# A change to a kernel

A Trainium2 kernel in raw Bass. Each change is traced through the code before it is run; then its result is given, and at the end why.

## The inputs

From the reference program:

~~~python
D_MODEL = 1024
BATCH = 1
SEQ = 256
DEPTH = 1
HEAD_DIM = 64
N_HEADS = D_MODEL // HEAD_DIM
N_HEADS_SB = N_HEADS // 2
N_HEADS_DIL = N_HEADS - N_HEADS_SB
D_SB = N_HEADS_SB * HEAD_DIM
D_DIL = N_HEADS_DIL * HEAD_DIM
DIL_PATTERNS = ((128, 1), (512, 4), (2048, 16))
BLOCK = 128
N_BUCKETS = 32
MAX_DISTANCE = 2048
N_EXPERTS = 16
N_GROUPS = 4
EXPERTS_PER_GROUP = N_EXPERTS // N_GROUPS
TOP_K = 2
D_FF_EXPERT = 1024
ALPHA = (2.0 * DEPTH) ** 0.25
BETA = (8.0 * DEPTH) ** -0.25
LN_EPS = 1e-5
NEG_INF = -1e30
CTX_LEN = 256
GRID_W = 64
N_RET_HEADS = 4
RET_QK_DIM = 256
RET_V_DIM = 512
RET_CHUNK = 128
N_MLA_HEADS = 8
MLA_Q_RANK = 384
MLA_KV_RANK = 256
MLA_QK_NOPE = 128
MLA_QK_ROPE = 64
MLA_V_DIM = 128
Q_BLOCK = 128
N_EXPERTS_2 = 32
TOP_K_2 = 4
D_FF_EXPERT_2 = D_MODEL
SWIGLU_LIMIT = 7.0
SWIGLU_ALPHA = 1.702
MOE_BLOCK = 128
ROPE_BASE = 10000.0
EPS = 1e-6
_drawn_inputs = setup_inputs
def setup_inputs(seed=0):
    out = dict(first_inputs(seed))
    for name, value in second_inputs(seed + 1).items():
        if name != "x":
            out[name + "_2"] = value
    return out
def setup_inputs(seed=0):
    import zlib
    import numpy as np
    out = dict(_drawn_inputs(seed))
    spreads = {}
    factors = {'b_router': 5.929,
     'norm1_g_2': 7.927,
     'norm2_g_2': 3.806,
     'ada_b_2': 3.651,
     'mla_q_norm_g_2': 8.0,
     'mla_w_uq_2': 3.077,
     'mla_kv_norm_g_2': 8.0,
     'router_b_2': 6.555,
     'exp_b_gu_2': 22.782,
     'exp_b_down_2': 64.0,
     'final_norm_g_2': 8.149}
    for name, (base, spread) in spreads.items():
        noise = np.random.default_rng([zlib.crc32(name.encode()), seed]).standard_normal(out[name].shape)
        drawn = base * np.exp(spread * noise) if base else spread * noise
        out[name] = __import__('jax').numpy.asarray(drawn.astype(out[name].dtype))
    for name, factor in factors.items():
        out[name] = (out[name] * factor).astype(out[name].dtype)
    return out
~~~

## The kernel

This version passes the check below. Parts that the changes do not touch are left out, as marked.

~~~python
import math
from contextlib import ExitStack
import numpy as np
import concourse.bass as bass
from concourse import mybir
F32 = mybir.dt.float32
I32 = mybir.dt.int32
ALU = mybir.AluOpType
ACT = mybir.ActivationFunctionType
AX_X = mybir.AxisListType.X
P = 128
T = 256
# ... lines 13 to 17 left out
SLOTS = 6
SLOT = 4096
BUF = 2048
CAP = 64
FF = 1024
# ... lines 23 to 30 left out
RH, RQK, RV = 4, 256, 512
MH, QR, KVR, NOPE, ROPE, MV = 8, 384, 256, 128, 64, 128
# ... lines 33 to 35 left out
DVE_STAGES = (
# ... lines 37 to 43 left out
VEC = {}
# ... lines 45 to 50 left out
def shape_constants():
# ... lines 52 to 86 left out
    where, at = {}, 0
# ... lines 88 to 91 left out
CONSTS, CAT = shape_constants()
def two_block_kernel(nc, a, consts, bias_rows, mod_rows, out):
    with ExitStack() as ctx:
# ... lines 95 to 97 left out
        def S(name):
            if name not in sems:
                sems[name] = ctx.enter_context(nc.semaphore(name))
            return sems[name]
# ... lines 102 to 105 left out
        ring = sb("ring", SLOTS * SLOT)
# ... lines 107 to 129 left out
        banks = [ctx.enter_context(nc.psum_tensor(f"bank{i}", [P, 512], F32)) for i in range(8)]
        def C(name, rows=P):
            lo, hi = CAT[name]
            return cst[0:rows, lo:hi]
        def B(i, cols=BUF, at=0):
            return pool[:, i * BUF + at:i * BUF + at + cols]
        def slot(phase, n):
            at = PLACE[phase][n % len(PLACE[phase])]
# ... lines 138 to 141 left out
        ident, ones, before, suffix, flip = C("ident"), C("ones"), C("before"), C("suffix"), C("flip")
# ... lines 143 to 157 left out
        ln2 = B(1).rearrange("p (w d) -> p w d", w=2)
# ... lines 159 to 165 left out
        xg_rows_of = {"m1": B(8, 512, 1536), "m2": B(5, 512)}
        early_rk = pool[:, 6 * BUF:8 * BUF].rearrange("p (k f) -> p k f", k=KC)
# ... lines 168 to 171 left out
        latT = B(1).rearrange("p (k t) -> p k t", k=KC)
        ctxT = B(2).rearrange("p (k t) -> p k t", k=KC)
# ... lines 174 to 180 stand in the diff
        dec2 = B(3, 1024, 1024).rearrange("p (j t) -> p j t", j=4)
        ret = ring[:, 3 * SLOT:4 * SLOT].rearrange("p (t c) -> p t c", t=TC)
# ... lines 183 to 185 left out
        retT = pool[:, 7 * BUF:9 * BUF].rearrange("p (c t) -> p c t", c=16)
# ... lines 187 to 198 left out
        knT = [w.rearrange("p (h t) -> p h t", h=MH) for w in (B(9), ring[:, SLOT:SLOT + BUF])]
        mv = [w.rearrange("p (j c) -> p j c", j=2) for w in (B(10), B(3))]
# ... lines 201 to 270 left out
        def moe_units(m, e):
            if m == "m1":
                cut = [(w, 512, i) for w in (a["w_gate"][0], a["w_up"][0], a["w_down"][0]) for i in range(2)]
            else:
# ... lines 275 to 280 stand in the diff
        PLACE = {"a": (0, 1, 2, 3, 4, 5), "m1": (4, 5, 0, 2, 3, 1), "b": (4, 5, 0, 2), "m2": (3, 1, 5, 0, 2, 4)}
        BEFORE = {"a": {}, "m1": {j: ("a", len(units_a) - 6 + at) for j, at in enumerate((0, 1, 2, 4, 5, 3))},
                  "b": {n: ("m1", n) for n in range(4)},
                  "m2": {0: ("rows", 0), 1: ("rows", 1), **{j: ("b", len(units_b) - 6 + j) for j in range(2, SLOTS)}}}
        SPLITS = (5, 9)
        def zero_rows(m):
            return y_slot if m == "m1" else hid
        def scratch_of(m):
            return B(8) if m == "m1" else B(9)
        def rt_logits(m):
            return scratch_of(m)[:, 1024:1024 + TC * MOE[m][0]]
        def route_parts(m):
            E, NB = MOE[m]
            at = 0
# ... lines 295 to 299 left out
        tiles, uses, turn = {}, [0] * 8, [0]
# ... lines 301 to 309 left out
        def filled(ins, name):
            ins.then_inc(S(f"bank_full{tiles[name][0]}"), 1)
        def tile(eng, name):
            bank, use = tiles[name]
            eng.wait_ge(S(f"bank_full{bank}"), use + 1)
            return banks[bank]
        unit_done, counted = {}, {"a": 0, "b": 0}
        def multiplied(phase, n, by):
            if by in tiles:
                unit_done[phase, n] = (S(f"bank_full{tiles[by][0]}"), tiles[by][1] + 1)
            else:
                counted[phase] += 1
                by.then_inc(S(f"{phase}_used"), 1)
                unit_done[phase, n] = (S(f"{phase}_used"), counted[phase])
        def freed(ins, name):
            ins.then_inc(S(f"bank_free{tiles[name][0]}"), 1)
        block = ctx.enter_context(nc.Block())
        @block.tensor
        def _(pe):
            mm = nc.tensor.matmul
            tp = nc.tensor.transpose
            def landed(phase, n):
                slots = len(PLACE[phase])
                first = 16 if (phase, n % slots) == ("b", 3) else 0
                pe.wait_ge(S(f"{phase}_full{n % slots}"), first + 16 * (n // slots + 1))
# ... lines 335 to 363 left out
            def down_proj(name, phase, n0, units, srcT, turned, among=8):
                ps = {(t, f): open_tile(pe, (name, t, f), among=among) for t in range(TC) for f in range(2)}
                for u in range(units):
# ... lines 367 to 369 left out
                    for k in range(4):
                        kk = 4 * u + k
# ... lines 372 to 378 left out
            def half_proj(name, phase, n0, srcT, t, u, fs, ks, last=False):
                landed(phase, n0 + u)
                w = part(phase, n0 + u, 4, 1024)
                for k in ks:
                    kk = 4 * u + k
# ... lines 384 to 472 left out
            def sb_suffix(p):
                pe.wait_ge(S("sb_softplus"), p + 1)
                for j, h in enumerate((2 * p, 2 * p + 1)):
                    sp = sb_work[:, p % 2, 2, j * 384:(j + 1) * 384]
# ... lines 477 to 552 left out
                ps = open_tile(pe, ("knc", hp), bank=bank)
# ... lines 554 to 561 left out
                ps = open_tile(pe, ("mvc", t, g), bank=bank)
# ... lines 563 to 569 left out
            def logits(m, srcT, t, w, gs=(0, 1)):
                E, _ = MOE[m]
                ps = banks[tiles[m, "logits", t][0]]
# ... lines 573 to 655 left out
            def context_rk(mp_, bank):
                pe.wait_ge(S("ld_ctx"), 32)
                ps = open_tile(pe, (("kc", 0), mp_), bank=bank)
                for c in range(2):
                    for k in range(KC):
                        i = mm(ps[:, c * T:(c + 1) * T], early_rk[:, k, (2 * mp_ + c) * P:(2 * mp_ + c + 1) * P],
                               ctxT[:, k, :], start=(k == 0), stop=(k == KC - 1))
                filled(i, (("kc", 0), mp_))
            def moe(m, src):
                E, NB = MOE[m]
                sel, gate, posm, nb, selT, gateT, bsel, rnd = route_parts(m)
# ... lines 667 to 673 stand in the diff
                    for t in range(TC):
                        for f in range(2):
                            i = mm(XG[half[f], :], pick[:, t, :], src[:, t, f * 512:(f + 1) * 512], start=(t == 0), stop=(t == TC - 1))
                    i.then_inc(S(f"{m}_rowed"), 1)
                def turn_gathered():
                    for c in range(4):
                        i = tp(XG[:, c * P:(c + 1) * P], xg_rows[:, c * P:(c + 1) * P], ident)
                    i.then_inc(S(f"{m}_gathered"), 1)
                def biases():
                    for w, dst in ((0, G), (1, U)):
                        for f in range(2):
# ... lines 685 to 695 stand in the diff
                    for w, dst in ((0, G), (1, U)):
                        for k in range(2):
                            for f in range(2):
                                at = w * FF + f * 512
                                i = mm(dst[half[f], :], chunks[2 * j + k], weights[j][:, k, at:at + 512],
                                       start=False, stop=(j == 3 and k == 1))
                    i.then_inc(S(f"{m}_used"), 1)
                def scatter(last=False):
                    for t in range(TC):
                        for f in range(2):
                            i = mm(Y[t, f][:, :], put[half[f], t * P:(t + 1) * P], y_slot[half[f], :],
                                   start=False, stop=last, skip_group_check=True)
                            if last:
                                filled(i, (m, "Y", t, f))
                    if not last:
                        i.then_inc(S(f"{m}_scattered"), 1)
                def turn_hidden():
                    for c in range(4):
                        i = tp(DN[:, c * P:(c + 1) * P], hid[:, c * P:(c + 1) * P], ident)
                    i.then_inc(S(f"{m}_turned"), 1)
                def turn_put():
                    for t in range(TC):
                        i = tp(XG[:, t * P:(t + 1) * P], pick_g[:, t, :, :], ident)
                    i.then_inc(S(f"{m}_put_ps"), 1)
                token_chunks, hid_chunks = ([w[:, c * P + f * CAP:c * P + (f + 1) * CAP] for f in range(2) for c in range(4)]
# ... lines 721 to 730 stand in the diff
                mm(ps[0:E, 2 * E:2 * E + 1], sel[:, 0:E], ones[:, 0:1], start=True, stop=False)
                mm(ps[0:E, 2 * E:2 * E + 1], sel[:, E:2 * E], ones[:, 0:1], start=False, stop=True)
                mm(ps[:, 0:E], before, sel[:, 0:E], start=True, stop=True)
                mm(ps[:, E:2 * E], ones, sel[:, 0:E], start=True, stop=False)
# ... lines 735 to 740 stand in the diff
                    start_sums(m)
# ... lines 742 to 744 left out
                gather()
# ... lines 746 to 754 left out
                turn_gathered()
                for b in (1, 2):
                    pe.wait_ge(S(f"bank_free{b}"), uses[b])
                keep_warm(G, 3)
                if biased:
                    pe.wait_ge(S("ld_moe_bias"), 48)
# ... lines 761 to 768 stand in the diff
                mm(ps[0:1, 2 * TC * NB + NB:2 * TC * NB + NB + 1], nb, ones[0:E, 0:1], start=True, stop=True)
                for t in range(TC):
                    mm(ps[:, t * NB:(t + 1) * NB], selT[:, t * P:(t + 1) * P], bsel, start=True, stop=False)
                    mm(ps[:, t * NB:(t + 1) * NB], ones[0:E, :], rnd, start=False, stop=True)
# ... lines 773 to 780 stand in the diff
                def first_block():
                    pe.wait_ge(S(f"{m}_pick"), 2)
                    gather()
                    pe.wait_ge(S(f"{m}_y_slot"), 1)
                    pe.wait_ge(S(f"{m}_put"), 1)
                    if biased:
                        scatter()
# ... lines 788 to 790 left out
                    turn_hidden()
                    pe.wait_ge(S(f"{m}_rows"), 2)
# ... lines 793 to 800 stand in the diff
                    pe.wait_ge(S(f"{m}_pick_g"), 1)
# ... lines 802 to 809 stand in the diff
                        pe.wait_ge(S(f"{m}_put"), i + 1)
                        scatter()
                        pe.wait_ge(S(f"{m}_pick"), i + 2)
# ... lines 813 to 821 stand in the diff
                        for j in (4, 5):
                            pe.wait_ge(full[j], 16 * i + 16)
                            product(DN, hid_chunks, j)
                        pe.wait_ge(S(f"{m}_pick_g"), i + 1)
                        pe.wait_ge(S(f"{m}_xgT"), i + 2)
                        turn_put()
# ... lines 828 to 843 stand in the diff
                pe.wait_ge(S(f"{m}_put"), n)
                scatter()
                pe.wait_ge(S(f"{m}_pick_g"), n)
                turn_put()
                pe.wait_ge(S(f"{m}_hid"), n + 1)
                turn_hidden()
                pe.wait_ge(S(f"{m}_hidT"), n)
                for j in (4, 5):
                    pe.wait_ge(full[j], 16 * n)
                    product(DN, hid_chunks, j)
                pe.wait_ge(S(f"{m}_y_slot"), n + 1)
                pe.wait_ge(S(f"{m}_put"), n + 1)
                scatter(last=True)
                turn[0] += -turn[0] % 8
            for t in range(TC):
# ... lines 859 to 861 left out
                open_tile(pe, ("m1", "logits", t), bank=t)
                for g in range(2):
                    pe.wait_ge(S("nT_ready"), 2 * t + g + 1)
                    logits("m1", nT, t, rw1, gs=(g,))
                if t == 0:
# ... lines 867 to 872 stand in the diff
                    for g in range(2):
# ... lines 874 to 891 left out
                ps = open_tile(pe, (("kc", 1), mp_))
# ... lines 893 to 911 left out
            transposes("rkT", rk_rows, 4)
            pe.wait_ge(S("rotated"), 8)
            transposes("rqT", rq_rows, 4)
# ... lines 915 to 918 left out
            pe.wait_ge(S("rkT_ready"), 8)
            pe.wait_ge(S("rqT_ready"), 4)
            def scores(h):
                for jp in range(2):
# ... lines 923 to 930 stand in the diff
            for h in range(RH):
# ... lines 932 to 984 left out
            unit_done["rows", 0] = (S(f"bank_full{tiles['retT', 7][0]}"), tiles["retT", 7][1] + 1)
# ... lines 986 to 1021 left out
                    ps = open_tile(pe, ("mv", t, g))
# ... lines 1023 to 1042 left out
            def mla_logits(p):
                hp, t = p // TC, p % TC
                ps = [open_tile(pe, ("s", 2 * p + e)) for e in range(2)]
                for e in range(2):
                    half = slice(e * ROPE, (e + 1) * ROPE)
# ... lines 1048 to 1060 left out
            def mla_values(hp):
                pe.wait_ge(S("mpT_ready"), 2 * TC * (hp + 1))
# ... lines 1063 to 1088 left out
            unit_done["rows", 1] = (S(f"bank_full{tiles['mo', MH - 1][0]}"), tiles["mo", MH - 1][1] + 1)
# ... lines 1090 to 1134 left out
        def _(sp):
            def stream(phase, units, free):
                slots = len(PLACE[phase])
                for n, (src, k, f) in enumerate(units):
                    if n >= slots:
                        sp.wait_ge(*unit_done[phase, n - slots])
                    elif free:
                        sp.wait_ge(*free[BEFORE[phase][n][1]])
                    dst = part(phase, n, k, f)
                    if phase == "a" and n == 0:
                        dst, src = dst[:, :, T:], cols(a["w_in"][0], T, T)
                    sp.dma_start(dst, src).then_inc(S(f"{phase}_full{n % slots}"), 16)
                    if phase == "a" and n == 1:
                        sp.dma_start(cst[:, P:], consts[:, P:]).then_inc(S("ld_const"), 16)
                    if phase == "a" and n == 2:
                        sp.dma_start(ctx_rows, a["ctx_2"][0].rearrange("(t p) d -> p t d", p=P)).then_inc(S("ld_ctx"), 16)
            def experts(m):
                E, NB = MOE[m]
                for j, src in enumerate(moe_units(m, 0)):
                    if m == "m1" and j == SLOTS - 1:
                        sp.wait_ge(S("nT_ready"), 4)
                        sp.wait_ge(S("m1_rows_made"), TC + 1)
# ... lines 1157 to 1168 stand in the diff
                        sp.dma_start(moe_slot(m, j), src).then_inc(S(f"{m}_full{j}"), 16)
                return [(S(f"{m}_used"), SLOTS * n + j + 1) for j in range(SLOTS)]
            sp.dma_start(cst[:, 0:P], consts[:, 0:P]).then_inc(S("ld_ident"), 16)
            for t in range(TC):
                sp.dma_start(x_rows[:, t, :], a["x"][0, t * P:(t + 1) * P, :]).then_inc(S(("ld_x", "stored")[t]), 16)
            sp.dma_start(part("a", 0, KC, 512)[:, :, 0:T], cols(a["w_in"][0], 0, T)).then_inc(S("b_full3"), 16)
            stream("a", units_a, None)
            stream("b", units_b, experts("m1"))
            experts("m2")
            for t in range(TC):
                for f in range(2):
                    c = slice(f * 512, (f + 1) * 512)
                    sp.wait_ge(*stage(f"out_{t}{f}"))
                    sp.dma_start(out[0, t * P:(t + 1) * P, c], y_rows2[:, t, c]).then_inc(S("stored"), 16)
            sp.wait_ge(S("stored"), 16 + 16 * 2 * TC)
        @block.gpsimd
        def _(pool_eng):
            def load(dst, src, sem):
                pool_eng.dma_start(dst, src).then_inc(S(sem), 16)
            def spread(ap, n):
                return ap.partition_broadcast(n)
            roots = [0]
            def root_of(x):
                roots[0] += 1
                pool_eng.wait_ge(S("root_asked"), roots[0])
# ... lines 1194 to 1198 left out
            pool_eng.wait_ge(S("root_set"), 1)
            nc.gpsimd.memset(root[:, :], 1.0).then_inc(S("root_set"), 1)
            pool_eng.wait_ge(S("root_set"), 2)
            nc.gpsimd.memset(silc, 0.0).then_inc(S("root_set"), 1)
            pool_eng.wait_ge(S("root_set"), 3)
            nc.gpsimd.memset(rel33[32:33, :], 1.0).then_inc(S("root_set"), 1)
            pool_eng.wait_ge(S("root_set"), 4)
            nc.gpsimd.memset(rw1[:, :], 0.0).then_inc(S("root_set"), 1)
            pool_eng.wait_ge(S("root_set"), 5)
            load(rel33[0:32, :], a["rel_bias"], "ld_rel")
            rows = {"g_sb": a["g_sb"][0], "g_dil": a["g_dil"][0], "n1g": a["norm1_g_2"][0], "n2g": a["norm2_g_2"][0],
                    "qng": a["mla_q_norm_g_2"][0], "kvg": a["mla_kv_norm_g_2"][0], "c": a["c_2"][0],
                    "cctx": a["c_ctx_2"], "ada_b": a["ada_b_2"][0], "ln1g": a["ln1_g"][0], "ln1b": a["ln1_b"][0]}
            for name, v in rows.items():
                lo, hi = VEC[name]
# ... lines 1214 to 1222 left out
            pool_eng.wait_ge(*stage("bias_rows_ready"))
            load(bias_rows, bias8[0:HEADS, :], "bias_stored")
            pool_eng.wait_ge(S("bias_stored"), 16)
            shifted = bass.AP(bias_rows.tensor, 0, [[1, P], [384, HEADS], [1, 256]])
            load(hankel, shifted, "ld_hankel")
            inverse_roots(2 * HEADS)
            root_of(root[:, 2 * HEADS:2 * HEADS + TC])
            tile(pool_eng, ("L", HEADS - 1))
            load(ln1[:, 0, :], spread(a["ln1_g"][0], P), "ld_ln")
            load(ln1[:, 1, :], spread(a["ln1_b"][0], P), "ld_ln")
            inverse_roots(2 * HEADS)
            inverse_roots(1)
            pool_eng.wait_ge(S("ld_ln"), 32)
            pool_eng.wait_ge(S("n1_ready"), 2)
            nc.gpsimd.tensor_tensor(x_rows[:, 0, :], n1_rows[:, 0, :], ln1[:, 0, :], ALU.mult).then_inc(S("m1_rows_made"), 1)
            inverse_roots(1)
            tile(pool_eng, ("m1", "logits", 1))
            load(ln2[:, 0, :], spread(a["ln2_g"][0], P), "ld_ln")
            load(ln2[:, 1, :], spread(a["ln2_b"][0], P), "ld_ln")
            for at in range(4):
                root_of(root[:, at:at + 1])
            pool_eng.wait_ge(*stage("consts_ready"))
            m3 = mod[:, :].rearrange("p (c w) -> p c w", w=2)
            columns = (m3[:, 16:24, 0], m3[:, 40:48, 0], sc2[:, :], m3[:, 24:32, 0])
            for w, column in enumerate(columns):
                pool_eng.dma_start(mod_rows[w].rearrange("(k p) -> p k", p=P), column,
                                   allow_slow_non_contiguous=True).then_inc(S("bias_stored"), 16)
            inverse_roots(*([TC] * (RH + 2)))
            pool_eng.wait_ge(S("bias_stored"), 16 + 16 * len(columns))
            pool_eng.wait_ge(S("mT_ready"), MH)
            load(bgu_rows, a["exp_b_gu_2"][0], "ld_moe_bias")
            for w, row in ((0, gate_bc[:, 0, :]), (2, mod_bc[:, 0, :]), (3, mod_bc[:, 1, :])):
                load(row, spread(mod_rows[w], P), "bc_ready")
# ... lines 1256 to 1258 left out
            pool_eng.wait_ge(*stage("x3_00"))
            nc.gpsimd.memset(y_slot, 0.0).then_inc(S("root_set"), 1)
            pool_eng.wait_ge(S("root_set"), 6)
# ... lines 1262 to 1267 left out
        def _(act):
# ... lines 1269 to 1274 left out
            def evac(dst, name, view, sem, scale=1.0, func=ACT.Copy):
# ... lines 1276 to 1282 stand in the diff
                return ps[:, :].rearrange("p (c t) -> p c t", c=2)
            for t in range(TC):
                evac(xT[:, 0:4, t * P:(t + 1) * P], ("xT", t, 0), lambda ps: ps[:, :].rearrange("p (c q) -> p c q", c=4), "xT_ready")
            def heads_out(kind, mp_):
                dst = dict(q_sb=qk_sb[0], k_sb=qk_sb[1], q_dl=qk_dl[0], k_dl=qk_dl[1])[kind]
                evac(pairs(dst, mp_), (kind, mp_), two, "qk_ready", HD ** -0.5 if kind[0] == "q" else 1.0)
            for mp_ in range(2):
                heads_out("q_sb", mp_)
            ss = stat[:, 32:36]
            act.wait_ge(S("ld_ctx"), 16)
# ... lines 1293 to 1299 left out
            lo = VEC["c"][0]
# ... lines 1301 to 1335 left out
            for cp in range(4):
# ... lines 1337 to 1342 left out
                act.wait_ge(S("ctxT_ready"), 2 * cp + 2)
                freed(act.nop(), ("cT", cp))
            ada_out(1)
            for g in range(4):
                ps = tile(act, ("flip", g))
                freed(af(hankel[:, 2 * g:2 * g + 2, :], ps[:, :].rearrange("p (h k) -> p h k", h=2), ACT.Copy), ("flip", g))
                act.wait_ge(S(f"bank_free{tiles['flip', g][0]}"), tiles["flip", g][1] + 1)
# ... lines 1350 to 1354 left out
            def context_turned():
# ... lines 1356 to 1359 left out
                    i.then_inc(S("cknTc_ready"), 1)
# ... lines 1361 to 1369 stand in the diff
                if h >= 2:
                    act.wait_ge(S("dl_values_done"), h - 1)
                evac(dl_pT[:, h % 2, :], ("pT", h), lambda ps: ps[:, 0:384], "dl_pT_ready")
# ... lines 1373 to 1400 left out
            def evac_half(dst, name, t, g, sem):
                evac(dst[:, 4 * g:4 * g + 4, t * P:(t + 1) * P], (name, t, g), lambda ps: ps[:, :].rearrange("p (c q) -> p c q", c=4), sem)
# ... lines 1403 to 1407 left out
            def moe(m):
                XG, G, _, DN = banks[0:4]
# ... lines 1410 to 1417 left out
                def activated(i):
                    if m == "m1":
                        act.wait_ge(S(f"{m}_used"), SLOTS * i + 8)
                        act.wait_ge(S(f"{m}_hid"), i + 1)
                        af(act_g, G[:, :], ACT.Silu).then_inc(S(f"{m}_act"), 1)
# ... lines 1423 to 1426 left out
                def down_out(i):
                    act.wait_ge(S(f"{m}_used"), SLOTS * i + 12)
                    act.wait_ge(S(f"{m}_scattered"), i + 1)
                    act.activation(y_slot, DN[:, :], ACT.Copy).then_inc(S(f"{m}_y_slot"), 1)
# ... lines 1431 to 1433 left out
                def blocks(lo, hi):
                    with act.Fori(lo, hi) as i:
                        activated(i)
                        act.wait_ge(S(f"{m}_rowed"), i + 2)
                        rows_out()
                        if m == "m1":
                            down_out(i)
# ... lines 1441 to 1447 stand in the diff
                activated(n - 1)
                if m == "m1":
                    down_out(n - 1)
            act.wait_ge(*stage("m1_shifted"))
            e1 = route_parts("m1")[1]
            af(e1, e1, ACT.Exp).then_inc(stage("m1_exp")[0], 1)
            for g in range(2):
# ... lines 1455 to 1461 stand in the diff
            def latent_out(t):
# ... lines 1463 to 1483 left out
            def rows_back(name, j0):
                for t in range(TC):
                    for g in range(2):
                        evac(in_rows[:, j0 + t, g * 512:(g + 1) * 512], (name, t, g), lambda ps: ps[:, :], "in_rows_ready")
# ... lines 1488 to 1496 left out
            af(lg[:, 8:16], lg[:, 8:16], ACT.Ln, bias=1.0).then_inc(stage("decay_log")[0], 1)
# ... lines 1498 to 1504 stand in the diff
            rss = stat[:, 36:44]
            for h in range(RH):
                for t in range(TC):
                    evac(ret[:, t, h * RV:(h + 1) * RV], ("rg", h, t), lambda ps: ps[:, :], "ret_gate", func=ACT.Silu)
                for g in range(4):
                    if h >= 2 and g == 0:
                        tile(act, ("ro", h - 2, 1))
                    evac(pairs(uT[h % 2], g), ("u", h, g), two, "uT_ready")
# ... lines 1513 to 1544 left out
            def mla_exp(j):
# ... lines 1546 to 1549 left out
                act.wait_ge(S(f"bank_free{tiles['s', j][0]}"), tiles["s", j][1] + 1)
                act.nop().then_inc(S("mla_exp"), 1)
            def mla_turned(j):
                p, e = j // 2, j % 2
                hp, t = p // TC, p % TC
# ... lines 1555 to 1597 left out
        def _(dve):
# ... lines 1599 to 1607 left out
            def mark(ins, name):
                marks[name] = marks.get(name, 0) + 1
                sem, value = stage(name) if name in DVE_STAGES else (S(name), marks[name])
                ins.then_inc(sem, 1)
                dve.wait_ge(sem, value)
# ... lines 1613 to 1622 left out
            def two(ps):
# ... lines 1624 to 1681 left out
            def ada_unit(q, u):
                n = UA["ada", q, u]
                dve.wait_ge(S(f"a_full{n % SLOTS}"), 16 * (n // SLOTS + 1))
# ... lines 1685 to 1742 left out
            def head_norm(w, sem):
# ... lines 1744 to 1747 left out
                mark(i, sem)
# ... lines 1749 to 1757 left out
            def ask_root(x, at, scale, eps):
                chain_root[0] += 1
                ts(root[:, at:at + x.shape[1]], x, scale, eps, ALU.mult, ALU.add).then_inc(S("root_asked"), 1)
# ... lines 1761 to 1818 left out
            v.memset(put, 0.0).then_inc(S("m1_put"), 1)
# ... lines 1820 to 1838 left out
            shifted_rows(0)
# ... lines 1840 to 1847 stand in the diff
            def choose_groups():
                m, E, G = "m1", E1, E1 // GRP
# ... lines 1850 to 1854 left out
                gs, hit = stat[:, 0:TC * G], stat[:, 8:8 + TC * G]
                gs3, hit3 = (w.rearrange("p (t g) -> p t g", t=TC) for w in (gs, hit))
                eq, gt = (B(5, 128, 512 + 128 * i).rearrange("p (g i j) -> p g i j", g=TC * G, i=GRP) for i in range(2))
                for t in range(TC):
                    ps = tile(dve, (m, "logits", t))
# ... lines 1860 to 1886 left out
            def choose_one(t):
                E = E2
# ... lines 1889 to 1910 left out
            def moe(m):
                E, NB = MOE[m]
                sel, gate, posm, nb, selT, gateT, bsel, rnd = route_parts(m)
                XG, G, U, DN = banks[0:4]
                pos3 = posb[:, 0:TC * NB].rearrange("p (t b) -> p t b", t=TC)
                gat3 = gateb[:, 0:TC * NB].rearrange("p (t b) -> p t b", t=TC)
                row = C("iota")[:, 0:CAP]
# ... lines 1918 to 1926 left out
                def expert(column):
                    v.tensor_copy(this_expert, column.to_broadcast([E2, CAP])).then_inc(S("m2_expert"), 1)
# ... lines 1929 to 1984 left out
                def hidden(i):
                    if m == "m1":
                        dve.wait_ge(S(f"{m}_act"), i + 1)
                        dve.wait_ge(S(f"{m}_used"), SLOTS * i + 10)
                        tt(hid_lined, natural(act_g), natural(U[:, :]), ALU.mult).then_inc(S(f"{m}_hid"), 1)
                    else:
                        dve.wait_ge(S("m2_used"), SLOTS * i + 10)
                        ts(gate_1, G[:, :], LIMIT, None, ALU.min).then_inc(S("m2_gate"), 1)
                        ts(up_1, U[:, :], LIMIT, -LIMIT, ALU.min, ALU.max).then_inc(S("m2_halves"), 1)
# ... lines 1994 to 1998 left out
                    v.tensor_copy(hidT, DN[:, :]).then_inc(S(f"{m}_hidT"), 1)
                def down_out(i):
                    dve.wait_ge(S(f"{m}_used"), SLOTS * i + 12)
                    dve.wait_ge(S(f"{m}_scattered"), i + 1)
                    tt(y_slot, DN[:, :], gate2_halves, ALU.mult).then_inc(S(f"{m}_y_slot"), 1)
# ... lines 2004 to 2025 left out
            dve.nop().then_inc(S("m1_y_slot"), 1)
            moe("m1")
            asked = []
            for t in range(TC):
                st = stat[:, 96:108]
                for f in range(2):
                    ps = tile(dve, ("m1", "Y", t, f))
                    xs = x_rows[:, t, f * 512:(f + 1) * 512]
                    link(stt(xs, xs, ALPHA, ps[:, :], ALU.mult, ALU.add))
                    freed(dve.nop(), ("m1", "Y", t, f))
                    layer_stats(x_rows, t, f, st)
                link(v.bn_aggr(mean_var[:, t, :], st))
                asked.append(ask_root(mean_var[:, t, 1:2], t, 1.0, LN_EPS))
            dve.wait_ge(S("ld_ln"), 64)
            def centred(t):
                link(stt(x_rows[:, t, :], x_rows[:, t, :], mean_var[:, t, 0:1], ln2[:, 0, :], ALU.subtract, ALU.mult))
            def normed(t):
                mark(stt(x_rows[:, t, :], x_rows[:, t, :], mean_var[:, t, 1:2], ln2[:, 1, :], ALU.mult, ALU.add), f"x2_{t}")
# ... lines 2044 to 2087 left out
            for kind, u, t in in_turn:
                dst = {"rk": rk_rows, "rq": rq_rows}[kind]
# ... lines 2090 to 2094 left out
            def weights(h):
# ... lines 2096 to 2099 left out
                    ps = tile(dve, ("S", h, jp))
# ... lines 2101 to 2163 left out
                    ps = tile(dve, ("mv", t, g))
# ... lines 2165 to 2264 left out
~~~

## The check

Each version is built for the chip and then run in the instruction-level simulator with its race detector on. The run must end, and the outputs must be finite and agree with the reference within bounds. A version can fail by a data race, a semaphore race, a deadlock, NaN or inf, wrong values, a read of memory that it has not written, or a refusal by the build. The simulator fills memory that was never written with NaN and refuses most reads of bytes that still belong to an earlier tile.

## Change 1, to the kernel above

~~~diff
--- before.py
+++ after.py
@@ -174,7 +174,7 @@
         rq_rows = B(3).rearrange("p (t d) -> p t d", t=TC)
         rk_rows = ring[:, 3 * SLOT:3 * SLOT + BUF].rearrange("p (t d) -> p t d", t=TC)
         rqT = B(4).rearrange("p (c t) -> p c t", c=8)
-        rkT = pool[:, 5 * BUF:7 * BUF].rearrange("p (c t) -> p c t", c=8)
+        rkT = [B(5 + i).rearrange("p (c t) -> p c t", c=8) for i in range(2)]
         uT = [B(7 + i).rearrange("p (k t) -> p k t", k=KC) for i in range(2)]
         in_rows = ring[:, SLOT:2 * SLOT].rearrange("p (j d) -> p j d", j=4)
         dec = B(3, 1024).rearrange("p (j t) -> p j t", j=4)
@@ -275,6 +275,17 @@
                 cut = [(a["exp_w_gu_2"][0], 256, i) for i in range(4)]
                 cut += [(a["exp_w_down_2"][0], 512, i) for i in range(2)]
             return [w[bass.ds(e, 1), n * i:n * i + n, :].rearrange("o (p k) f -> p (o k) f", p=P) for w, n, i in cut]
+        RING1 = SLOTS + 1
+        STILL1 = RING1 * SLOTS
+        loose = [B(1, 1024), B(1, 1024, 1024), B(5, 1024, 1024), B(4, 1024, 1024)]
+        def narrow_place(u):
+            return u % RING1 if u < STILL1 else u % SLOTS
+        def narrow_rows(u):
+            at = narrow_place(u)
+            if at < SLOTS:
+                w = moe_slot("m1", at)
+                return [w[:, k, :] for k in range(4)]
+            return loose
         def moe_slot(m, j):
             return part(m, j, 2, 2048) if m == "m2" and j < 4 else part(m, j, 4, 1024)
         MOE = {"m1": (E1, NB1), "m2": (E2, NB2)}
@@ -667,7 +678,7 @@
                 XG, G, U, DN = banks[0:4]
                 xg_rows = xg_rows_of[m]
                 Y = {(t, f): banks[4 + 2 * t + f] for t in range(TC) for f in range(2)}
-                full = [S(f"{m}_full{j}") for j in range(SLOTS)]
+                full = [S(f"{m}_full{j}") for j in range(RING1 if m == "m1" else SLOTS)]
                 weights = [moe_slot(m, j) for j in range(SLOTS)]
                 half = [slice(f * CAP, (f + 1) * CAP) for f in range(2)]
                 def gather():
@@ -685,11 +696,12 @@
                             at = w * FF + f * 512
                             i = mm(dst[half[f], :], this_expert, bgu_rows[:, at:at + 512], start=True, stop=False)
                     i.then_inc(S(f"{m}_biased"), 1)
-                def product(dst, chunks, j):
+                def product(dst, chunks, j, rows=None):
                     for k in range(4):
                         kk = 4 * (j % 2) + k
+                        row = rows[k] if rows else weights[j][:, k, :]
                         for f in range(2):
-                            i = mm(dst[half[f], :], chunks[kk], weights[j][:, k, f * 512:(f + 1) * 512],
+                            i = mm(dst[half[f], :], chunks[kk], row[:, f * 512:(f + 1) * 512],
                                    start=(kk == 0), stop=(kk == KC - 1))
                     i.then_inc(S(f"{m}_used"), 1)
                 def both_products(chunks, j):
@@ -721,10 +733,17 @@
                                             for w in (xgT, hidT))
                 biased = m == "m2"
                 def up(j):
-                    if biased:
-                        both_products(token_chunks, j)
-                    else:
-                        product((G, U)[j // 2], token_chunks, j)
+                    both_products(token_chunks, j)
+                def landings(u):
+                    return 16 * (4 if narrow_place(u) == SLOTS else 1)
+                def narrow_came(u):
+                    pe.wait_ge(full[narrow_place(u)], landings(u) * (u // RING1 + (2 if narrow_place(u) < SLOTS else 1)))
+                def narrow_up(u):
+                    narrow_came(u)
+                    product((G, U)[u % SLOTS // 2], token_chunks, u % SLOTS, narrow_rows(u))
+                def narrow_down(u):
+                    narrow_came(u)
+                    product(DN, hid_chunks, u % SLOTS, narrow_rows(u))
                 ps = open_tile(pe, (m, "pos"), bank=3)
                 keep_warm(ps, 0 if m == "m1" else 3)
                 pe.wait_ge(*stage(f"{m}_chosen"))
@@ -735,6 +754,9 @@
                 filled(mm(ps[:, E:2 * E], before, sel[:, E:2 * E], start=False, stop=True), (m, "pos"))
                 pe.nop().then_inc(S(f"{m}_used"), SLOTS)
                 pe.nop().then_inc(S(f"{m}_put_ps"), 1)
+                if m == "m1":
+                    for at in range(SLOTS):
+                        pe.nop().then_inc(full[at], 16)
                 pe.wait_ge(S("bank_free0"), uses[0])
                 pe.wait_ge(S(f"{m}_rows_made"), TC + 1 if m == "m1" else TC)
                 if m == "m1":
@@ -761,8 +783,11 @@
                     pe.wait_ge(S("m2_expert"), 1)
                     biases()
                 pe.wait_ge(S(f"{m}_xgT"), 1)
-                pe.wait_ge(full[0], 16)
-                up(0)
+                if biased:
+                    pe.wait_ge(full[0], 16)
+                    up(0)
+                else:
+                    narrow_up(0)
                 pe.wait_ge(*stage(f"{m}_laid"))
                 ps = open_tile(pe, (m, "table"), bank=3)
                 mm(ps[0:1, 2 * TC * NB:2 * TC * NB + NB], C("pidx", E), bsel, start=True, stop=True)
@@ -773,8 +798,11 @@
                     i = mm(ps[:, (TC + t) * NB:(TC + t + 1) * NB], gateT[:, t * P:(t + 1) * P], bsel, start=True, stop=True)
                 filled(i, (m, "table"))
                 for j in (1, 2, 3):
-                    pe.wait_ge(full[j], 16)
-                    up(j)
+                    if biased:
+                        pe.wait_ge(full[j], 16)
+                        up(j)
+                    else:
+                        narrow_up(j)
                 pe.wait_ge(S("bank_free3"), uses[3])
                 pe.wait_ge(*stage(f"{m}_table"))
                 n = pe.value_load(table[0:1, NB2:NB2 + 1], min_val=E, max_val=NB - 1)
@@ -793,8 +821,11 @@
                     turn_gathered()
                     pe.wait_ge(S(f"{m}_hidT"), 1)
                     for j in (4, 5):
-                        pe.wait_ge(full[j], 16)
-                        product(DN, hid_chunks, j)
+                        if biased:
+                            pe.wait_ge(full[j], 16)
+                            product(DN, hid_chunks, j)
+                        else:
+                            narrow_down(j)
                     if biased:
                         pe.wait_ge(S("m2_expert"), 2)
                         biases()
@@ -802,8 +833,11 @@
                     pe.wait_ge(S(f"{m}_xgT"), 2)
                     turn_put()
                     for j in range(4):
-                        pe.wait_ge(full[j], 32)
-                        up(j)
+                        if biased:
+                            pe.wait_ge(full[j], 32)
+                            up(j)
+                        else:
+                            narrow_up(SLOTS + j)
                 def blocks(lo, hi):
                     with pe.Fori(lo, hi) as i:
                         pe.wait_ge(S(f"{m}_y_slot"), i + 1)
@@ -813,9 +847,8 @@
                         gather()
                         pe.wait_ge(S(f"{m}_hid"), i + 2)
                         turn_hidden()
-                        if biased:
-                            pe.wait_ge(S("m2_expert"), i + 2)
-                            biases()
+                        pe.wait_ge(S("m2_expert"), i + 2)
+                        biases()
                         pe.wait_ge(S(f"{m}_rows"), i + 2)
                         turn_gathered()
                         pe.wait_ge(S(f"{m}_hidT"), i + 1)
@@ -828,16 +861,51 @@
                         for j in range(4):
                             pe.wait_ge(full[j], 16 * i + 32)
                             up(j)
+                def narrow_block(i, b=None):
+                    pe.wait_ge(S("m1_put"), i + 1)
+                    pe.wait_ge(S("m1_pick"), i + 2)
+                    gather()
+                    pe.wait_ge(S("m1_y_slot"), i + 1)
+                    scatter()
+                    pe.wait_ge(S("m1_hid"), i + 2)
+                    turn_hidden()
+                    pe.wait_ge(S("m1_rows"), i + 2)
+                    turn_gathered()
+                    pe.wait_ge(S("m1_hidT"), i + 1)
+                    for j in (4, 5):
+                        if b is None:
+                            pe.wait_ge(full[j], 16 * i + 16)
+                            product(DN, hid_chunks, j)
+                        else:
+                            narrow_down(SLOTS * b + j)
+                    pe.wait_ge(S("m1_pick_g"), i + 1)
+                    pe.wait_ge(S("m1_xgT"), i + 2)
+                    turn_put()
+                    for j in range(4):
+                        if b is None:
+                            pe.wait_ge(full[j], 16 * i + 32)
+                            product((G, U)[j // 2], token_chunks, j)
+                        elif b + 1 < RING1:
+                            narrow_up(SLOTS * (b + 1) + j)
+                        else:
+                            pe.wait_ge(full[j], 16 * (RING1 + 1))
+                            product((G, U)[j // 2], token_chunks, j)
+                def narrow_blocks(lo, hi):
+                    with pe.Fori(lo, hi) as i:
+                        narrow_block(i)
                 first_block()
                 if m == "m1":
                     for mp_, bank in ((0, 0), (1, 3)):
                         done = SPLITS[mp_]
-                        blocks(1 if mp_ == 0 else SPLITS[0], done)
+                        for b in range(1, SPLITS[0]) if mp_ == 0 else range(SPLITS[0], RING1):
+                            narrow_block(b, b)
+                        if mp_:
+                            narrow_blocks(RING1, SPLITS[1])
                         pe.wait_ge(S("m1_y_slot"), done + 1)
                         pe.wait_ge(S("m1_put"), done + 1)
                         context_rk(mp_, bank)
                         pe.wait_ge(S(f"bank_free{bank}"), uses[bank])
-                    blocks(SPLITS[1], n - 1)
+                    narrow_blocks(SPLITS[1], n - 1)
                 else:
                     blocks(1, n - 1)
                 pe.wait_ge(S(f"{m}_y_slot"), n)
@@ -867,6 +935,7 @@
                     context_values(0, 1, 5)
             for g in range(2):
                 context_values(1, g, 6 + g)
+            unit_done["loose", 0] = (S(f"bank_full{tiles['m1', 'logits', 1][0]}"), tiles["m1", "logits", 1][1] + 1)
             moe("m1", x_rows)
             def turn_back(name, srcT):
                 for t in range(TC):
@@ -923,8 +992,7 @@
                     ps = open_tile(pe, ("S", h, jp))
                     for j in range(2):
                         for c in range(2):
-                            at = (2 * jp + j) * P
-                            i = mm(ps[:, j * T:(j + 1) * T], rkT[:, 2 * h + c, at:at + P], rqT[:, 2 * h + c, :],
+                            i = mm(ps[:, j * T:(j + 1) * T], rkT[jp][:, 2 * h + c, j * P:(j + 1) * P], rqT[:, 2 * h + c, :],
                                    start=(c == 0), stop=(c == 1))
                     filled(i, ("S", h, jp))
             scores(0)
@@ -1157,12 +1225,25 @@
                         sp.dma_start(early_rk, units_b[UB["rk", 0]][0]).then_inc(S("ld_ctx"), 16)
                     sp.wait_ge(*unit_done[BEFORE[m][j]])
                     sp.dma_start(moe_slot(m, j), src).then_inc(S(f"{m}_full{j}"), 16)
-                for j, src in enumerate(moe_units(m, 1)):
-                    sp.wait_ge(S(f"{m}_used"), SLOTS + j + 1)
-                    sp.dma_start(moe_slot(m, j), src).then_inc(S(f"{m}_full{j}"), 16)
+                if m == "m1":
+                    for u in range(SLOTS, STILL1):
+                        src = moe_units(m, u // SLOTS)[u % SLOTS]
+                        if u >= RING1:
+                            sp.wait_ge(S("m1_used"), u)
+                        if narrow_place(u) < SLOTS:
+                            sp.dma_start(moe_slot(m, narrow_place(u)), src).then_inc(S(f"m1_full{narrow_place(u)}"), 16)
+                            continue
+                        if u < RING1:
+                            sp.wait_ge(*unit_done["loose", 0])
+                        for k, dst in enumerate(loose):
+                            sp.dma_start(dst, src[:, k, :]).then_inc(S(f"m1_full{SLOTS}"), 16)
+                else:
+                    for j, src in enumerate(moe_units(m, 1)):
+                        sp.wait_ge(S(f"{m}_used"), SLOTS + j + 1)
+                        sp.dma_start(moe_slot(m, j), src).then_inc(S(f"{m}_full{j}"), 16)
                 sp.wait_ge(*stage(f"{m}_table"))
                 n = sp.value_load(table[0:1, NB2:NB2 + 1], min_val=E, max_val=NB - 1)
-                with sp.Fori(2, n) as i:
+                with sp.Fori(RING1 if m == "m1" else 2, n) as i:
                     e = sp.value_load(table[0:1, bass.ds(i, 1)], min_val=0, max_val=E - 1)
                     for j, src in enumerate(moe_units(m, e)):
                         sp.wait_ge(S(f"{m}_used"), SLOTS * i + j + 1)
@@ -1276,7 +1357,8 @@
                 ps = tile(act, name)
                 freed(af(dst, view(ps), func, scale=scale), name)
                 act.wait_ge(S(f"bank_free{tiles[name][0]}"), tiles[name][1] + 1)
-                act.nop().then_inc(S(sem), 1)
+                if sem:
+                    act.nop().then_inc(S(sem), 1)
             def pairs(dst, cp):
                 return dst[:, 2 * cp:2 * cp + 2, :]
             def two(ps):
@@ -1361,9 +1443,9 @@
                 act.wait_ge(S("cknTc_ready"), 2)
                 freed(act.nop(), "ckcT")
             def context_keys_out(hp):
-                evac(pairs(knT[0], hp), ("knc", hp), two, "knc_ready")
+                evac(pairs(knT[0], hp), ("knc", hp), two, None)
             def context_values_out(t, g):
-                evac(mv[0][:, t, g * 512:(g + 1) * 512], ("mvc", t, g), lambda ps: ps[:, :], "mvc_ready")
+                evac(mv[0][:, t, g * 512:(g + 1) * 512], ("mvc", t, g), lambda ps: ps[:, :], None)
             den = stat[:, 0:16].rearrange("p (h t) -> p h t", t=2)
             nmx = stat[:, 16:32].rearrange("p (h t) -> p h t", t=2)
             def dl_copy(h):
@@ -1441,7 +1523,7 @@
                 if m == "m1":
                     for mp_ in range(2):
                         blocks(0 if mp_ == 0 else SPLITS[0], SPLITS[mp_])
-                        evac(rkT[:, 2 * mp_:2 * mp_ + 2, 0:T], (("kc", 0), mp_), two, "rkT_ready", RQK ** -0.5)
+                        evac(pairs(rkT[0], mp_), (("kc", 0), mp_), two, "rkT_ready", RQK ** -0.5)
                     blocks(SPLITS[1], n - 1)
                 else:
                     blocks(0, n - 1)
@@ -1455,7 +1537,7 @@
                 context_values_out(1, g)
             moe("m1")
             def context_rk_out(mp_):
-                evac(rkT[:, 4 + 2 * mp_:4 + 2 * mp_ + 2, 0:T], (("kc", 1), mp_), two, "rkT_ready", RQK ** -0.5)
+                evac(pairs(rkT[0], 2 + mp_), (("kc", 1), mp_), two, "rkT_ready", RQK ** -0.5)
             def rows_square(t):
                 act.wait_ge(*stage(f"x2_{t}"))
                 af(B(3, 1024, 1024 * t), x_rows[:, t, :], ACT.Square, accum_out=ss[:, 2 + t:3 + t]).then_inc(stage(f"x2_ss{t}")[0], 1)
@@ -1498,7 +1580,7 @@
             latent_out(1)
             rows_back("hl", 2)
             for cp in range(4):
-                evac(rkT[:, 2 * cp:2 * cp + 2, T:2 * T], ("rkT", cp), two, "rkT_ready", RQK ** -0.5)
+                evac(pairs(rkT[1], cp), ("rkT", cp), two, "rkT_ready", RQK ** -0.5)
             for cp in range(4):
                 evac(pairs(rqT, cp), ("rqT", cp), two, "rqT_ready")
             ret_decay(0)
@@ -1840,8 +1922,8 @@
             dve.wait_ge(S("ld_ln"), 32)
             link(tt(x_rows[:, 1, :], n1_rows[:, 1, :], ln1[:, 0, :], ALU.mult))
             shifted_rows(1)
-            tie4 = B(5, 16, 1024).rearrange("p (i j) -> p i j", i=4)
-            first4 = B(5, 4, 1040)
+            tie4 = B(5, 16, 768).rearrange("p (i j) -> p i j", i=4)
+            first4 = B(5, 4, 784)
             row4 = C("iota")[:, 0:4]
             link(tt(tie4, row4.unsqueeze(1).to_broadcast([P, 4, 4]), bcast(row4, 4), ALU.is_lt))
             link(ts(first4, row4, -1.0, 4.0, ALU.mult, ALU.add))
~~~

### Trace

1. The hunks, in order.
 - `rkT` becomes a list: `B(5)` for the first 256 positions and `B(6)` for the rest.
 - New `RING1` = 7, `STILL1` = 42, `loose` (all of `B(1)`, the upper halves of `B(5)` and `B(4)`), `narrow_place`, `narrow_rows`.
 - `full` for m1 gains `m1_full6`.
 - `product` takes optional `rows`; `up` is for m2 only; `landings`, `narrow_came`, `narrow_up` and `narrow_down` are new.
 - PE nops add 16 to `m1_full0` to `m1_full5`.
 - The m1 waits in the prologue, `first_block`, and the new `narrow_block`/`narrow_blocks` replace the old ones.
 - `unit_done["loose", 0]` is the fill of `("m1", "logits", 1)`.
 - `scores` indexes `rkT[jp]`.
 - SP streams units 6 to 41 over seven places, then starts its loop at 7.
 - `evac` accepts no semaphore, and `knc_ready` and `mvc_ready` go; three rkT evacuations change views.
 - `tie4` and `first4` move to columns 768 and 784 of `B(5)`.

2. rkT shapes. The old tile was 8 by 512 over 4096 columns; each new part is 8 by 256 over 2048. `scores` used `at = (2 * jp + j) * P`, so jp = 0 covered positions 0 to 255 and jp = 1 covered 256 to 511. `rkT[jp][:, 2 * h + c, j * P:(j + 1) * P]` picks the same values. `pairs(rkT[0], mp_)` gives rows 2mp to 2mp+1, and `pairs(rkT[0], 2 + mp_)` gives rows 4 to 7. The layout is consistent.

3. Is writing rkT[0] during m1 safe against `loose`? At mp_ = 0 the evacuation writes `B(5)` columns 0 to 511, at mp_ = 1 columns 512 to 1023. `loose[2]` is `B(5, 1024, 1024)`, columns 1024 to 2047. They are disjoint. `early_rk` is `B(6)` and `B(7)`; the mid-MoE evacuations no longer reach `B(6)`. The later pair is filled after `moe("m1", x_rows)` on PE. Closed.

4. Do the moved scratch pieces collide? `eq` and `gt` sit at columns 512 to 639 and 640 to 767. `tie4` takes 768 to 783 and `first4` 784 to 787. All stay below 1024, so `loose[2]` does not touch them.

5. Semaphore counts of the places. Units 0 to 5 land once each in places 0 to 5; with the nop each sem reaches 32. `narrow_came(0)` waits 16 * (0 + 2) = 32, which needs both increments. Could a later load supply the 16? Unit 7 is the next for place 0, and SP first waits `m1_used` >= 7. The used sem starts at 6 by `pe.nop().then_inc(S(f"{m}_used"), SLOTS)`, so 7 means unit 0 has been consumed. No early fill is possible.

6. Middle trip: unit 7, place 0, waits 16 * (1 + 2) = 48, after nop, unit 0 and unit 7. Unit 6, place 6, waits 64 * (0 + 1), four DMAs of 16. Unit 13 waits 128, and its load waits `m1_used` >= 13, reached when unit 6 is done (6 + 6 + 1). These agree.

7. The handover at unit 42. Places 0 to 5 have each landed six times, so each sem is 16 + 96 = 112. SP's loop at i = 7 adds 16, making 128. `narrow_block(6, 6)` waits `16 * (RING1 + 1)` = 128. The dynamic `narrow_block(i)` waits `16 * i + 32`, at i = 7 for block 8: 144, the ninth value. The tail waits 16 * n. SP waits `SLOTS * 7 + j + 1` = 43 + j, meaning unit 36 + j is consumed; place j was last read by unit 35 + j. Safe.

8. Can the order on PE and SP deadlock? PE consumes units 0 to 3, then 4 and 5, then 6 to 9; SP issues in unit order. Unit 6 needs only the logits fill, and unit 7 needs unit 0 consumed. No cycle shows. In `narrow_block` the gather now precedes the `y_slot` wait; the gather writes XG in bank 0 after `m1_pick`, while scatter writes banks 4 to 7, and the printed waits on `m1_pick` are unchanged.

9. Operand legality. `rows[k]` is a [128, 1024] view sliced to 512 columns, so each matmul still writes at most one bank. `loose` pieces match `src[:, k, :]` of [128, 1024]. Nothing here is refused.

10. Removed signals: `knc_ready` and `mvc_ready` are now raised nowhere. No printed line waits on them; lines 1048 to 1060 and 1063 to 1088, among others, are left out, so this rests unseen.

11. Who else owns `loose`? `loose = [B(1, 1024), B(1, 1024, 1024), ...]` covers columns 0 to 2047 of `B(1)`, the whole buffer. The printed kernel has `ln2 = B(1).rearrange("p (w d) -> p w d", w=2)`, the same 2048 columns, and no hunk moves it. Who writes ln2, and when? GpSimd runs `tile(pool_eng, ("m1", "logits", 1))`, then `load(ln2[:, 0, :], spread(a["ln2_g"][0], P), "ld_ln")` and the same for `ln2[:, 1, :]`.

12. Against that, SP at unit 6 runs `sp.wait_ge(*unit_done["loose", 0])`, which is the same `bank_full` value of the same tile, and then issues four DMAs, the first two into `B(1)`. Is there another order between the two queues? Before unit 6, SP waited for `m1_rows_made` at TC + 1 = 3. GpSimd's increment of that comes at the `x_rows[:, 0, :]` multiply, which is ahead of the ln2 loads, so it orders nothing after them. SP has no printed wait on `ld_ln`, and GpSimd does not wait on `m1_used` or `m1_full6` before its loads. The Trainium skill's DMA page says that DMAs from different issuing engines run on the same 16 engines and interleave, and that only a completion semaphore orders them.

13. Does the reuse go on? Units 13, 20, 27, 34 and 41 write `B(1)` again, and PE reads it for units 6, 13 and so on through `rows[k]`. ln2 is wanted only after the MoE: DVE waits `dve.wait_ge(S("ld_ln"), 64)` and `centred` reads `ln2[:, 0, :]`. That wait is met by the early loads, and nothing reloads ln2. So besides two unordered writes, PE's read of unit 6 is unordered with the ln2 write, and the norm scales would hold expert weights afterwards.

14. `B(4)` upper half: the printed user is `rqT`, evacuated well after m1. Other users before it are left out, so nothing is claimed of it.

15. Weighing. The counting of the seven-place ring holds, and the rkT split holds. The first fault met is the overlap in `B(1)`: GpSimd's ln2 DMA and SP's unit 6 DMA start from the same event with no edge between them, on every schedule. Wrong norm rows would follow later, but the race detector meets the two writes first. The forecast is a data race.

Verdict before the run: it fails with a data race (chance of passing: 3 in 100).

### Result

The version failed with a data race.

~~~text
RaceCondition: Single-core race (core 0)
WRITE(pool) without proper synchronization with prior op WRITE(pool) that updates ld_ln to 48, but this WRITE only waited on ld_ln >= 32. Both are SDMA packets (numbered per (queue, engine) ring, over the whole run, in the order their producers registered them): prior is packets on SWDGE queue 0 (qPoolDynamic) engines 0,1,2,3,4,5,6,7,8,9,10,11,12,13,14,15 (#22 on engine 0); current is packets on HWDGE queue of SP (qSPDynamicHW) engines 0,1,2,3,4,5,6,7,8,9,10,11,12,13,14,15 (#35 on engine 0): different DMA queues, and nothing but a waited semaphore orders packets across queues. Remedy: wait the [cut]
Prior Instruction I-3751 :  PL DMACopy wait:S[bank_full1]>=19 out=[dt.float32@pool_set+2048:[[22528, 128], [1, 1024]]] in=[dt.float32@in_ln2_g_set:[[0, 128], [1, 1024]]] queue=qPoolDynamic mode=Copy oob_is_err=True cce_op=AluOpType.bypass single_packet=False ant_dge_precooked=False  update:S[ld_ln]+=16
Current Instruction I-3364 :  SP DMACopy wait:S[bank_full1]>=19 out=[dt.float32@pool_set+2048:[[22528, 128], [1, 1024]]] in=[dt.float32@in_w_gate_set+1048576:[[4096, 128], [1, 1024]]] queue=qSPDynamicHW mode=Copy oob_is_err=True cce_op=AluOpType.bypass single_packet=False ant_dge_precooked=True  update:S[m1_full6]+=16
~~~

## Trying a fix

Steps 11 to 13 found this. `pool_set+2048` is `B(1)`: I-3751 loads ln2, raising `ld_ln` to 48; I-3364 loads unit 6, both after `bank_full1` reaches 19. The repair must put ln2 after unit 41's read: `m1_used` 6 + 42 = 48, which also saves the norm rows.

~~~diff
--- before.py
+++ after.py
@@ -1319,4 +1319,5 @@
             inverse_roots(1)
             tile(pool_eng, ("m1", "logits", 1))
+            pool_eng.wait_ge(S("m1_used"), SLOTS + STILL1)
             load(ln2[:, 0, :], spread(a["ln2_g"][0], P), "ld_ln")
             load(ln2[:, 1, :], spread(a["ln2_b"][0], P), "ld_ln")
~~~

The wait at 48 follows PE's last read of the seventh place, and that read follows the landing of unit 41, so both ln2 loads come after every `B(1)` load. The next printed GpSimd roots likely answer DVE requests made after the MoE, so the wait should close no cycle. The left-out users of the upper halves of `B(4)` and `B(5)` and of the removed signals remain a risk, but a pass is the likelier result. Chance of passing: 72 in 100.

The patched version passed the check.

The pass confirms that the wait at 48 removes the race and closes no cycle; that the next roots answer requests made after the MoE was a guess at left-out lines, and the run fits it. The patched version was not run on a chip. The patch cures the fault without surplus order: unit 41 is the last streamed unit that is read from `B(1)`. It gives up the overlap of the `ln2` loads with units 0 to 41, though not with the blocks that the loop streams from block 7 on, and leaves `tile(pool_eng, ("m1", "logits", 1))` redundant.

## Why change 1 failed

Before the change no expert weights went to `B(1)`, so `ln2` could load as soon as the logits were filled. The rule is on the Trainium skill's DMA page: a shared start event orders nothing across queues, and only a waited completion semaphore does.

A chip is harmed: unit 6 may be mixed with norm rows, and later units overwrite `ln2` before `centred` reads it.

The trace in hindsight. Steps 11 and 12 decided it: the two users of `B(1)`, started by one event with no edge between them.

Step 3 has a false remark: "the mid-MoE evacuations no longer reach `B(6)`". They did not reach it before either: rows 0 to 3 of 512 columns end at column 2047, inside `B(5)`. Its disjointness from `loose[2]` still holds.



Steps 10 and 14 rested on left-out lines. The patched version also leaves those signals out and keeps the upper half of `B(4)` in `loose`, so the simulator met no fault there. The overwritten norm rows of step 13 were not run on their own; the patched version lacks that fault, since it loads `ln2` after unit 41 has been read.

To carry over. When a change lends an existing buffer to new data, list every view of those columns and each view's writes and last read. Two loads that write the same bytes are not ordered by a start event that they share, on one DMA queue or on two; one must be ordered after the other's completion, here by the wait on `m1_used`.
